# A change to a kernel

A Trainium2 kernel in raw Bass. Each change is traced through the code before it is run; then its result is given, and at the end why.

## The inputs

From the reference program:

~~~python
D_MODEL = 1024
BATCH = 1
SEQ = 512
DEPTH = 1
ATTN_HEADS = 8
HEAD_DIM = 64
ATTN_WIDTH = ATTN_HEADS * HEAD_DIM
MOBA_BLOCK = 256
MOBA_TOPK = 3
MOBA_QCHUNK = 128
REL_BUCKETS = 32
REL_MAX_DISTANCE = 2048
GMLP_WIDTH = D_MODEL // 2
GMLP_GROUPS = 8
GMLP_GROUP_DIM = GMLP_WIDTH // GMLP_GROUPS
GMLP_CHUNK = 128
PEER_HEADS = 8
PEER_NKEYS = 128
PEER_EXPERTS = PEER_NKEYS * PEER_NKEYS
PEER_QDIM = 128
PEER_HALF = PEER_QDIM // 2
PEER_TOPK = 16
PEER_TOKCHUNK = 128
IN_WIDTH = 3 * ATTN_WIDTH + 2 * GMLP_WIDTH + 2 * D_MODEL
NORM_EPS = 1e-6
NEG_INF = -1e30
kernel_name = "hybrid_moba_gmlp_peer_block"
_drawn_inputs = setup_inputs
def setup_inputs(seed: int = 0) -> dict:
    key = jax.random.key(seed)
    ks = jax.random.split(key, 24)
    f32 = jnp.float32
    L = DEPTH
    def nrm(k, shape, scale):
        return jax.random.normal(k, shape, f32) * scale
    return {
        "x": nrm(ks[0], (BATCH, SEQ, D_MODEL), 1.0),
        "c": nrm(ks[1], (BATCH, D_MODEL), 1.0),
        "ada_w": nrm(ks[2], (L, D_MODEL, 6 * D_MODEL), 0.5 * D_MODEL ** -0.5),
        "ada_b": nrm(ks[3], (L, 6 * D_MODEL), 0.02),
        "pre_g1": 1.0 + nrm(ks[4], (L, D_MODEL), 0.02),
        "post_g1": 1.0 + nrm(ks[5], (L, D_MODEL), 0.02),
        "w_in": nrm(ks[6], (L, D_MODEL, IN_WIDTH), D_MODEL ** -0.5),
        "gmlp_ln_g": 1.0 + nrm(ks[7], (L, GMLP_WIDTH), 0.02),
        "gmlp_ln_b": nrm(ks[8], (L, GMLP_WIDTH), 0.02),
        "gmlp_w_s": nrm(ks[9], (L, GMLP_GROUPS, GMLP_CHUNK, GMLP_CHUNK), GMLP_CHUNK ** -0.5),
        "gmlp_b_s": 1.0 + nrm(ks[10], (L, GMLP_GROUPS, GMLP_CHUNK), 0.02),
        "rel_bias": nrm(ks[11], (REL_BUCKETS, ATTN_HEADS), 0.5),
        "w_branch_attn": nrm(ks[12], (L, ATTN_WIDTH, D_MODEL), ATTN_WIDTH ** -0.5),
        "w_branch_gmlp": nrm(ks[13], (L, GMLP_WIDTH, D_MODEL), GMLP_WIDTH ** -0.5),
        "w_out": nrm(ks[14], (L, D_MODEL, D_MODEL), D_MODEL ** -0.5),
        "pre_g2": 1.0 + nrm(ks[15], (L, D_MODEL), 0.02),
        "post_g2": 1.0 + nrm(ks[16], (L, D_MODEL), 0.02),
        "peer_w_query": nrm(ks[17], (L, D_MODEL, PEER_HEADS * PEER_QDIM), D_MODEL ** -0.5),
        "peer_sub_keys": nrm(ks[18], (L, 2, PEER_NKEYS, PEER_HALF), PEER_HALF ** -0.5),
        "peer_u": nrm(ks[19], (L, PEER_EXPERTS, D_MODEL), D_MODEL ** -0.5),
        "peer_v": nrm(ks[20], (L, PEER_EXPERTS, D_MODEL), D_MODEL ** -0.5),
    }
def setup_inputs(seed=0):
    import zlib
    import numpy as np
    out = dict(_drawn_inputs(seed))
    spreads = {}
    factors = {'gmlp_ln_g': 3.466, 'gmlp_ln_b': 3.648, 'gmlp_b_s': 2.87, 'post_g2': 8.0}
    for name, (base, spread) in spreads.items():
        noise = np.random.default_rng([zlib.crc32(name.encode()), seed]).standard_normal(out[name].shape)
        drawn = base * np.exp(spread * noise) if base else spread * noise
        out[name] = jnp.asarray(drawn.astype(out[name].dtype))
    for name, factor in factors.items():
        out[name] = (out[name] * factor).astype(out[name].dtype)
    return out
~~~

## The kernel

This version passes the check below. Parts that the changes do not touch are left out, as marked.

~~~python
from contextlib import ExitStack
import math
import numpy as np
import concourse.bass as bass
from concourse import mybir
P = 128
D = 1024
S = 512
NT = S // P
KD = D // P
HALF = 512
H, DH = 8, 64
AW = H * DH
GW = D // 2
G, GD = 8, 64
BUCKETS, MAX_DIST = 32, 2048
PH, NK, QD = 8, 128, 128
# ... lines 18 to 31 left out
BLOCKS = [("in", b) for b in IN_ORDER] + [(kind, b) for kind in ("branch", "out") for b in range(2)]
# ... lines 33 to 43 left out
def jobs_of(p):
    (kind, b), q = PAIRS[p]
    if kind == "in":
# ... lines 47 to 55 left out
ROWS = GRP + XGRP
DT = NT - 1
EX = P // 2
# ... lines 59 to 64 stand in the diff
OWN, SPLIT = NT - 1, NT - 2
POOL_ROWS = 2
def bucket_onehot():
# ... lines 68 to 76 left out
    at = 4 + 2 * h if h < 4 else 8 + h
# ... lines 78 to 84 left out
def place(jobs, some):
    for n, job in enumerate(jobs):
        JOBS.setdefault(job, len(JOBS))
        b = some[n % len(some)]
        PLACES[job] = (b, _used[b])
        _used[b] += 1
# ... lines 91 to 96 left out
for _p in range(2, 20):
    place(begun([_p]), (LOW, HIGH)[_p // 4 % 2])
    if ada_behind(_p) is not None:
        place([("ada", ada_behind(_p))], (((HIGH, LOW)[_p // 4 % 2])[3 if _p % 4 == 3 else 2],))
place(begun(fillers(0, 2)), HIGH)
place([("mix", q) for q in range(4)] + [("s", 0, i) for i in range(NT)], LOW)
place([("gT", t) for t in range(NT)], LOW)
_n = 0
for _h in range(H):
    place([("s", _h + 1, i) for i in range(NT) if _h + 1 < H], [(_n + i) % 4 for i in range(4)])
    _n += NT if _h + 1 < H else 0
    place(begun(pairs_before(_h)), HIGH)
    place([("pT", _h, i) for i in range(NT)], [(_n + i) % 4 for i in range(4)])
    _n += NT
    place(begun(pairs_behind(_h)), HIGH)
    place([("pv", _h)], [_n % 4])
    _n += 1
place(begun(range(36, 38)), HIGH)
place(begun(range(38, 40)), LOW)
place(begun(range(40, 42)), HIGH)
place(begun(range(42, 44)), LOW)
_rest = [("mT", t, f) for t in range(NT) for f in range(2)] + [("y", t, f) for t in range(2) for f in range(2)] \
    + [("h2T", 0, f) for f in range(2)] + [("pq", 0, f) for f in range(2)] + [("sc", 0, q) for q in range(4)] \
    + [("y", 2, f) for f in range(2)] \
    + [("h2T", 1, f) for f in range(2)] + [("pq", 1, f) for f in range(2)] + [("sc", 1, q) for q in range(4)] \
    + [("y", 3, f) for f in range(2)] \
    + [("kT", 0)] + [("h2T", 2, f) for f in range(2)] + [("pq", 2, f) for f in range(2)] + [("h2T", 3, f) for f in range(2)]
# ... lines 124 to 130 stand in the diff
def build(nc, x, c, ada_w, ada_b, rows_g, w_in, ln_gb, w_s, b_s, rel, w_branch, w_out, w_query, keys,
  u_exp, u_by_key, v_exp, hot, ident_in, anti_in, out):
    bias_dram = nc.dram_tensor("bias_scratch", [H, 2 * S], F32, kind="Internal").ap()
    ctx = ExitStack()
    with ctx:
        def sb(name, shape, dt=F32):
            return ctx.enter_context(nc.sbuf_tensor(name, shape, dt))
        def sem(name):
            return ctx.enter_context(nc.semaphore(name))
        base_byte = -(-nc.sbuf_base // 64) * 64
        def at(name, kb, shape, dt=F32):
            t = nc.alloc_sbuf_tensor_at(name, shape, dt, offset=base_byte + int(kb * 1024))
            return t[tuple(slice(None) for _ in shape)]
# ... lines 144 to 187 left out
        h2T = at("h2T", 119.5, [P, KD, S])
# ... lines 189 to 215 left out
        h2_hi = at("h2_hi", split_at, [P, KD, DS], F32R)
        h2_lo = at("h2_lo", split_at + 10, [P, KD, DS], F32R)
        picksT = at("picksT", 178.5, [P, 3, DS])
        h2x = at("h2x", 203.5, [P, D])
        idx_by = at("idx_by", 182.25, [P, NK // GRP, ROWS], U32)
        ex_picks = at("ex_picks", 183, [P, 2, EX])
        gate_by = at("gate_by", 175.5, [P, NK // GRP, ROWS])
# ... lines 223 to 229 left out
        staged = [at("staged0", 35.5, [P, NK, P]), at("staged1", 99.5, [P, NK, P]), at("staged2", 67.5, [P, NK, EX])]
        u_raw = at("u_raw", 35.5, [P, STEP, KD, P])
        v_raw = at("v_raw", 51.5, [P, STEP, D])
        w_row = at("w_row", 131.5, [P, STEP, DS])
        u_hi = at("u_hi", 137.5, [P, 2, KD, P], F32R)
        u_lo = at("u_lo", 145.5, [P, 2, KD, P], F32R)
        v_hi = at("v_hi", 153.5, [P, 2, D], F32R)
        v_lo = at("v_lo", 161.5, [P, 2, D], F32R)
        gel = at("gel", 169.5, [P, 2, DS])
        gated = at("gated", 172.5, [P, 2, DS])
        g_both = at("g_both", 177, [P, 2, DS, 2], F32R)
# ... lines 241 to 246 stand in the diff
        y_parts = at("y_parts", 111.5, [P, D])
        junk3 = at("junk3", 115.5, [P, D])
# ... lines 249 to 252 left out
        def y_bank(t, f):
            return (banks[2 * t + f] if t < DT - 1 else banks[6 + f])[:, :]
# ... lines 255 to 268 left out
        ccol, ecol, scol = cols(164, KD), cols(172, KD), cols(180, KD)
# ... lines 270 to 275 left out
        banks = [ctx.enter_context(nc.psum_tensor(f"bank{i}", [P, HALF], F32)) for i in range(8)]
        bank_full = [sem(f"bank_full{i}") for i in range(8)]
        bank_free = [sem(f"bank_free{i}") for i in range(8)]
# ... lines 279 to 295 left out
        x_in = [sem(f"x_in{t}") for t in range(NT)]
        c_in, col_in, gains_in, ident_landed, ln_in, ws_in, bs_in = (
            sem(n) for n in ("c_in", "col_in", "gains_in", "ident_landed", "ln_in", "ws_in", "bs_in"))
        ada_b2_in = sem("ada_b2_in")
        ada_in = [[sem(f"ada_in{r}_{half}") for half in range(2)] for r in range(3)]
        hot_in, rel_in, rel_mask, bias_out, bias_in, keys_in = (
            sem(n) for n in ("hot_in", "rel_in", "rel_mask", "bias_out", "bias_in", "keys_in"))
        blk_in = [[sem(f"blk_in{r}_{half}") for half in range(2)] for r in range(RING)]
        w_hi_done, w_lo_done, pairs_used, h_scaled, h_hi_done, h_lo_done, xn_ready = (
            sem(n) for n in ("w_hi_done", "w_lo_done", "pairs_used", "h_scaled", "h_hi_done", "h_lo_done", "xn_ready"))
        ya_copied, ya_hi_done, ya_lo_done, yg_copied, yg_hi_done, yg_lo_done = (
            sem(n) for n in ("ya_copied", "ya_hi_done", "ya_lo_done", "yg_copied", "yg_hi_done", "yg_lo_done"))
        cond_exp, cond_ready, sq_ready, rstd_ready, pool_const, pool_chain, dve_chain = (
            sem(n) for n in ("cond_exp", "cond_ready", "sq_ready", "rstd_ready", "pool_const", "pool_chain",
                             "dve_chain"))
        v_var, v_rs, v_normed, ws_masked, yg_ready, max_ready, exp_ready, p_ready = (
            sem(n) for n in ("v_var", "v_rs", "v_normed", "ws_masked", "yg_ready", "max_ready",
                             "exp_ready", "p_ready"))
        merged, x_new, h2_ready, idx_ready = (sem(n) for n in ("merged", "x_new", "h2_ready", "idx_ready"))
        wq_in, expd_ready, h2_hi_done, h2_lo_done, picks_ready, hot1_act, hot2_pool, hots_dve, apart_done = (
            sem(n) for n in ("wq_in", "expd_ready", "h2_hi_done", "h2_lo_done", "picks_ready", "hot1_act",
                             "hot2_pool", "hots_dve", "apart_done"))
        w_full, w_staged, picks_copied = sem("w_full"), sem("w_staged"), sem("picks_copied")
        picked, merge_read, own_gelu_done = (
            sem(n) for n in ("picked", "merge_read", "own_gelu_done"))
        w_stored = [sem(f"w_stored{i}") for i in range(2)]
        x_saved, x_returned = sem("x_saved"), sem("x_returned")
        u_raw_in, v_raw_in, w_row_in = ([sem(f"{n}{q}") for q in range(STEP)]
                                        for n in ("u_raw_in", "v_raw_in", "w_row_in"))
        u_hi_done, u_lo_done, v_hi_done, v_lo_done, a_full, gel_done, gated_done, g_hi_done, g_lo_done, v_done = (
            sem(n) for n in ("u_hi_done", "u_lo_done", "v_hi_done", "v_lo_done", "a_full", "gel_done",
                             "gated_done", "g_hi_done", "g_lo_done", "v_done"))
        y_full, y_squared, y_normed = sem("y_full"), sem("y_squared"), sem("y_normed")
        h2x_in, ex_ready, ex_in, ex_placed = (sem(n) for n in ("h2x_in", "ex_ready", "ex_in", "ex_placed"))
        fold_ready, parts_copied, folded = sem("fold_ready"), sem("parts_copied"), sem("folded")
        idx_u_set, idx_v_set, u_rows_in, v_rows_in, u_rows_used, v_rows_used = (
# ... lines 332 to 337 stand in the diff
        w_dram = nc.dram_tensor("w_scratch", [P, NK, DS - EX], F32, kind="Internal").ap()
        x_dram = nc.dram_tensor("x_scratch", [S, D], F32, kind="Internal").ap()
# ... lines 340 to 347 stand in the diff
            def __getitem__(self, b):
                at_b = slice(b, b + 1) if isinstance(b, int) else bass.ds(b, 1)
# ... lines 350 to 356 stand in the diff
                multiplied(eng, jobs[-1])
            else:
# ... lines 359 to 372 left out
        def w_src(kind, b):
            return sources[kind][:, b * HALF:(b + 1) * HALF].rearrange("(k p) n -> p k n", p=P)
        block = ctx.enter_context(nc.Block())
        @block.sync
        def _(sp):
# ... lines 378 to 400 left out
            for t in range(NT):
                sp.dma_start(xr[:, t, :], x[0, t * P:(t + 1) * P, :]).then_inc(x_in[t], 16)
# ... lines 403 to 430 left out
            for t in range(NT):
                sp.dma_start(xr[:, t, :], x[0, t * P:(t + 1) * P, :]).then_inc(x_in[t], 16)
            multiplied(sp, *group("ba"), *group("bg"))
# ... lines 434 to 442 stand in the diff
                sp.wait_ge(w_staged, DS_GROUPS * t + hi // 4)
                sp.dma_start(w_dram[:, :, t * P + lo:t * P + hi], staged[t][:, :, lo:hi]).then_inc(signal, 16)
# ... lines 445 to 451 stand in the diff
            sp.wait_ge(picks_ready, SPLIT + 1)
            sp.wait_ge(ex_ready, 1)
            for half in range(2):
                rows, cut = slice(half * EX, (half + 1) * EX), slice(half * EX, (half + 1) * EX)
                sp.dma_start(ex_picks[rows, 0], starts[EX:P, cut]).then_inc(ex_in, 16)
                sp.dma_start(ex_picks[rows, 1], picks[SPLIT][EX:P, 2, cut]).then_inc(ex_in, 16)
# ... lines 458 to 480 stand in the diff
            sp.dma_start(out[0, OWN * P:(OWN + 1) * P, :], acc0).then_inc(out_stored, 16)
            for t in range(DT):
# ... lines 483 to 488 left out
        def _(pool):
# ... lines 490 to 527 left out
            def gather(n, part, table, rows, ix, ix_set, landed):
                slots = slice(part * PART, (part + 1) * PART)
                at_n = slice(n, n + 1) if isinstance(n, int) else bass.ds(n, 1)
                pool.tensor_copy(ix[:, slots], idx_by[:, at_n, slots].rearrange("p o s -> p (o s)")).then_inc(ix_set[part], 1)
                pool.wait_ge(ix_set[part], n + 1)
                pool.nop().then_inc(pool_passed, 1)
                for s in range(part * PART, (part + 1) * PART):
                    pool.indirect_dma_start(out=rows[s], out_offset=None, in_=table,
                                            in_offset=bass.IndirectOffsetOnAxis(ap=ix[:, s:s + 1], axis=0))\
                        .then_inc(landed[part], 16)
# ... lines 538 to 541 left out
            def gate_rows(n, g, to, token, some):
# ... lines 543 to 556 left out
                for j in some:
# ... lines 558 to 562 left out
            pool.wait_ge(h2_ready, NT)
# ... lines 564 to 566 left out
            with pool.Fori(EARLY // 4, ALL_GROUPS // 4) as m:
# ... lines 568 to 570 left out
            multiplied(pool, *group("h2T"))
            pool.wait_ge(idx_ready, 1)
            pool.wait_ge(w_stored[1], 32)
# ... lines 574 to 579 stand in the diff
                for part in range(2):
                    pool.wait_ge(u_rows_used[part], n + 1)
                    pool.nop().then_inc(pool_passed, 1)
                    gather_u(n + 1, part)
                for part in range(2):
                    pool.wait_ge(v_rows_used[part], n + 1)
                    pool.nop().then_inc(pool_passed, 1)
                    gather_v(n + 1, part)
            with pool.Fori(0, N_STEP - 1) as n:
# ... lines 589 to 599 left out
        def _(pe):
# ... lines 601 to 604 left out
            def full(last, *job):
                last.then_inc(bank_full[PLACES[job][0]], 1)
            def product(job, pairs):
                o = start(*job)
                for k, (a, b) in enumerate(pairs):
                    last = pe.matmul(o[:, :], a, b, start=(k == 0), stop=(k == len(pairs) - 1))
                full(last, *job)
            def transposes(job, blocks):
                o = start(*job)
                for k, a in enumerate(blocks):
                    last = pe.transpose(o[:, k * P:(k + 1) * P], a, ident[:, :])
# ... lines 616 to 630 left out
            def columns(b):
# ... lines 632 to 635 left out
                for j in range(4):
                    last = pe.matmul(o[:, j:j + 1], sums[:, n % 2, j * P:(j + 1) * P], ones[:, 0:1], start=True, stop=True)
                full(last, "col", b)
            def pair(p, some=range(4)):
                block, q = PAIRS[p]
                jobs, first, last_pair = jobs_of(p)
# ... lines 642 to 652 left out
                for j, job in enumerate(jobs):
# ... lines 654 to 657 left out
                    for c in range(2):
# ... lines 659 to 663 left out
                        for n, (a, b) in enumerate(terms):
                            last = pe.matmul(o[:, :], a, b, start=(first and c == 0 and n == 0),
# ... lines 666 to 668 left out
                if not last_pair and 3 in some:
                    last.then_inc(pairs_used, 1)
# ... lines 671 to 699 left out
            for q in range(4):
                o = start("mix", q)
                for e in range(2):
                    g = 2 * q + e
                    last = pe.matmul(o[:, e * 256:(e + 1) * 256], wsT[:, g, :], zv[:, :, g * GD:(g + 1) * GD],
# ... lines 705 to 713 left out
            for h in range(H):
# ... lines 715 to 729 left out
                for j in range(NT):
                    last = pe.matmul(o[r0:r0 + DH, j * P:S], va[:, j, h * DH:(h + 1) * DH],
# ... lines 732 to 750 left out
            def h2_across(t):
                pe.wait_ge(h2_ready, t + 1)
                for f in range(2):
                    transposes(("h2T", t, f), [h2[t][:, (4 * f + k) * P:(4 * f + k + 1) * P] for k in range(4)])
            def query(t, n):
                f, j = n // 4, n % 4
                o = start("pq", t, f) if j == 0 else bank("pq", t, f)
                for k in range(KD):
                    last = pe.matmul(o[:, j * P:(j + 1) * P], wq[:, f, k, j * P:(j + 1) * P],
# ... lines 760 to 762 left out
            def match_keys(t, some=range(4)):
                for f in sorted({q // 2 for q in some}):
                    stored(pe, ("pq", t, f))
                for q in some:
                    o = start("sc", t, q)
                    for e in range(2):
                        last = pe.matmul(o[:, e * 256:(e + 1) * 256], pqT[:, 2 * q + e, :], skb,
# ... lines 770 to 774 left out
            def across(t):
                h2_across(t)
                stored(pe, ("h2T", t, 0), ("h2T", t, 1))
# ... lines 778 to 795 left out
            stored(pe, *[j for j in JOBS if j not in BESIDE and JOBS[j] >= JOBS["h2T", 3, 1] - 7])
            def spread(g, place, ones, gates):
# ... lines 798 to 801 left out
                    pe.wait_ge(w_staged, g - 1)
                for j in range(4):
# ... lines 804 to 809 stand in the diff
                spread(g, g, first_hot1[g % 2], first_hot2[g % 2])
                if g < len(WITH_GROUP):
                    step, t, n = WITH_GROUP[g]
                    if step == "query":
# ... lines 814 to 819 stand in the diff
            stored(pe, ("kT", 1), ("kT", 2))
            with pe.Fori(EARLY // 4, ALL_GROUPS // 4) as m:
                for q in range(4):
                    pe.wait_ge(hots_dve, m * 4 + (q - (EARLY - 1)))
# ... lines 824 to 831 stand in the diff
                for k in range(KD):
                    pe.matmul(o, u_hi[:, r, k], h2_hi[:, k], start=(k == 0), stop=False)
# ... lines 834 to 840 stand in the diff
                both = g_both[:, r, DS - EX:DS].rearrange("p t a -> p (t a)")
                for f in range(2):
                    o, half = banks[2 * (DT - 1) + f][:, :], slice(f * HALF, (f + 1) * HALF)
                    pe.matmul(o, both, v_hi[:, r, half], start=is_first, stop=False)
                    last = pe.matmul(o, both, v_lo[:, r, half], start=False, stop=is_last)
                if is_last:
                    last.then_inc(y_full, 1)
                for t in range(DT - 1):
                    hi, lo = (g_both[:, r, t * P:(t + 1) * P, a] for a in range(2))
                    for f in range(2):
                        o, half = banks[2 * t + f][:, :], slice(f * HALF, (f + 1) * HALF)
                        pe.matmul(o, hi, v_hi[:, r, half], start=is_first, stop=False)
                        pe.matmul(o, hi, v_lo[:, r, half], start=False, stop=False)
                        last = pe.matmul(o, lo, v_hi[:, r, half], start=False, stop=is_last)
                    if is_last:
                        last.then_inc(y_full, 1)
                if not is_last:
                    last.then_inc(v_done, 1)
# ... lines 859 to 875 stand in the diff
            for f in range(2):
                half = slice(f * HALF, (f + 1) * HALF)
                pe.matmul(banks[6 + f][EX:P, :], fold[:, 1], acc_x[:, half], start=True, stop=True)
                pe.wait_ge(parts_copied, f + 1)
                pe.matmul(banks[6 + f][0:EX, :], fold[:, 0], y_parts[:, half], start=True, stop=True).then_inc(folded, 1)
        @block.scalar
        def _(act):
# ... lines 883 to 892 left out
            for t in range(NT):
                act.wait_ge(x_in[t], 16)
                squares(0, t, xr[:, t, :], junk)
            for f in range(2):
                o = take(act, "ext", f)
                act.activation(ext[:, f * HALF:(f + 1) * HALF], o[0:H, :], ACT.Copy).then_inc(free("ext", f), 1)
            for t in range(NT):
                act.wait_ge(rstd_ready, t + 1)
                act.activation(nat[:, t, :], xr[:, t, :], ACT.Copy, scale=rstd(0, t)).then_inc(xn_ready, 1)
            for t in range(NT):
                for f in range(2):
                    o = take(act, "xT", t, f)
                    act.activation(quads(xnT, t, f), four(o), ACT.Copy).then_inc(free("xT", t, f), 1)
            def high(p):
# ... lines 907 to 910 left out
                act.activation(w_hi[hi_slot(p)], ring[:, SLOT[block], 2 * q:2 * q + 2], ACT.Copy).then_inc(w_hi_done, 1)
            def rows_high(q):
                act.wait_ge(h_scaled, q + 1)
                act.activation(hT_hi[:, 2 * q:2 * q + 2], xnT[:, 2 * q:2 * q + 2], ACT.Copy).then_inc(h_hi_done, 1)
            def bias_rows(heads):
                for h in heads:
                    o = take(act, "bt", h)
                    act.activation(bias[:, h, :], o[:, :], ACT.Copy).then_inc(free("bt", h), 1)
            def out_of_banks(b):
                for j in range(4):
                    o = take(act, "in", b, j)
                    done = free("in", b, j)
                    if b == 0:
                        act.activation(qT[:, j, :], o[:, :], ACT.Copy, scale=DH ** -0.5).then_inc(done, 1)
                    elif b < 3:
                        act.activation((kT, va)[b - 1][:, j, :], o[:, :], ACT.Copy).then_inc(done, 1)
                    else:
                        act.activation((zu, zv)[b - 3][:, j, :], o[:, :], ACT.Gelu_apprx_tanh).then_inc(done, 1)
# ... lines 929 to 965 left out
            for h in range(H):
# ... lines 967 to 983 left out
                act.activation(ya_raw[r0:r0 + DH, h // 2, :], o[r0:r0 + DH, :], ACT.Copy).then_inc(free("pv", h), 1)
                if h < 4:
                    high(27 + 2 * h)
                if h % 2 == 1:
                    stored(act, ("pv", h - 1), ("pv", h))
                    act.activation(ya_hi[:, h // 2], ya_raw[:, h // 2], ACT.Copy).then_inc(ya_hi_done, 1)
                if h in (0, 2):
                    half = slice(h, h + 2)
                    stored(act, *group("gT"))
                    act.activation(yg_hi[:, half], yg_raw[:, half], ACT.Copy).then_inc(yg_hi_done, 1)
            for p in range(38, 44):
                high(p)
            for t in range(NT):
                for f in range(2):
# ... lines 998 to 1000 left out
                    act.activation(quads(mT, t, f), four(o), ACT.Copy, scale=0.5).then_inc(free("mT", t, f), 1)
# ... lines 1002 to 1025 left out
            def h2_across(t):
                for f in range(2):
                    o = take(act, "h2T", t, f)
                    act.activation(quads(h2T, t, f), four(o), ACT.Copy).then_inc(free("h2T", t, f), 1)
            def query(t, f):
# ... lines 1031 to 1033 left out
                act.activation(pqT[:, 4 * f:4 * f + 4, :], four(o), ACT.Copy).then_inc(free("pq", t, f), 1)
            def match_keys(t, some=range(4)):
# ... lines 1036 to 1039 left out
                for q in some:
                    o = take(act, "sc", t, q)
                    act.activation(scores[:, t % 2, 2 * q:2 * q + 2, :], o[:, :].rearrange("p (e k) -> p e k", e=2),
                                   ACT.Copy).then_inc(free("sc", t, q), 1)
# ... lines 1044 to 1068 left out
            def stage(g, r, t, at_token):
# ... lines 1070 to 1072 left out
                act.activation(staged[t][:, :, tokens], o, ACT.Copy).then_inc(w_staged, 1)
            def stages(t, lo, hi):
                with act.Fori(lo, hi) as m:
# ... lines 1076 to 1089 left out
            act.wait_ge(h2_ready, NT)
# ... lines 1091 to 1094 left out
            first_hots(0)
            first_hots(1)
            query(2, 1)
# ... lines 1098 to 1103 stand in the diff
                if step == "query" and n in (3, 7):
                    query(t, n // 4)
                elif step == "match":
# ... lines 1107 to 1112 left out
            act.activation(h2_hi, h2T[:, :, 0:DS], ACT.Copy).then_inc(h2_hi_done, 1)
# ... lines 1114 to 1118 left out
            act.wait_ge(ex_in, 64)
            multiplied(act, ("kT", 1), *group("pq"))
# ... lines 1121 to 1156 stand in the diff
            act.wait_ge(w_stored[1], 32)
            act.wait_ge(w_staged, ALL_GROUPS)
            u_high(0, 0)
# ... lines 1160 to 1178 stand in the diff
            act.wait_ge(y_full, 1)
            for f in range(2):
                act.activation(y_parts[:, f * HALF:(f + 1) * HALF], banks[2 * (DT - 1) + f][:, :], ACT.Copy)\
# ... lines 1182 to 1192 left out
        def _(dve):
# ... lines 1194 to 1206 left out
            dve.tensor_copy(gain1_col, o[:, 2 * KD:3 * KD]).then_inc(free("colT"), 1)
# ... lines 1208 to 1380 left out
            def x_step(t):
                dve.wait_ge(rstd_ready, NORM_NO[1, t])
                dve.wait_ge(x_in[t], 32)
                link(dve.scalar_tensor_tensor(nat[:, t, :], nat[:, t, :], rstd(1, t), mod(2), ALU.mult, ALU.mult))
                dve.tensor_tensor(xr[:, t, :], xr[:, t, :], nat[:, t, :], ALU.add).then_inc(x_new, 1)
            def h2_step(t):
# ... lines 1387 to 1389 left out
                dve.tensor_tensor(rows, rows, mod(3), ALU.add).then_inc(h2_ready, 1)
# ... lines 1391 to 1396 left out
            def pick(t):
                side = [scores[:, t % 2, n // 2, (n % 2) * NK:(n % 2 + 1) * NK] for n in range(2 * PH)]
                place, top_f = places_of(t)
# ... lines 1400 to 1463 left out
                first = starts.rearrange("p (h k) -> p h k", h=PH)
# ... lines 1465 to 1510 left out
            dve.wait_ge(h2_ready, 2)
# ... lines 1512 to 1525 left out
            dve.tensor_tensor(h2_lo, h2T[:, :, 0:DS], h2_hi.bitcast(F32), ALU.subtract).then_inc(h2_lo_done, 1)
            by_four = [picks[OWN][:, a].rearrange("p (n s) -> p n s", s=GRP) for a in range(3)]
            mine = (slice(0, 3, 2), slice(0, 2)), (slice(4, 6), slice(2, 4))
            for to, of in mine:
                ins = dve.scalar_tensor_tensor(idx_by[:, :, to], by_four[0][:, :, of], float(NK), by_four[1][:, :, of],
# ... lines 1531 to 1538 left out
            with dve.Fori(EARLY // 4, ALL_GROUPS // 4) as m:
                for r in range(4):
# ... lines 1541 to 1544 left out
                    for j in range(4 if r % 2 == 0 else 4 - POOL_ROWS):
                        token = bass.ds(m * 16 + (4 * r + j), 1)
                        ins = dve.tensor_scalar(hot2[r][:, j], lane, picksT[:, 1, token], picksT[:, 2, token],
# ... lines 1548 to 1582 stand in the diff
                rows_in = 16 * PART
                if q < 2:
                    dve.wait_ge(u_rows_in[part], n * rows_in + rows_in)
                    for s in slots:
                        ins = dve.scalar_tensor_tensor(u_rows[s], u_rows[s], 1.0, h2x if s in EXTRA else h2_own,
                                                       ALU.mult, ALU.mult, accum_out=dots[:, s:s + 1])
                    ins.then_inc(u_rows_used[part], 1)
                    return
                after_first = not isinstance(n, int) or n > 0
                if q == 2:
                    dve.wait_ge(own_gelu_done, n + 1)
                    if after_first:
                        dve.wait_ge(v_rows_used[1], n)
                    at_n = slice(n, n + 1) if isinstance(n, int) else bass.ds(n, 1)
                    dve.tensor_tensor(coef, dots_gelu, gate_by[:, at_n].rearrange("p o s -> p (o s)"), ALU.mult)\
                        .then_inc(coef_tick, 1)
                    dve.wait_ge(coef_tick, n + 1)
                dve.wait_ge(v_rows_in[part], n * rows_in + rows_in)
                for s in slots:
                    into = acc_x if s in EXTRA else acc0
                    if s == 1 and after_first:
                        dve.wait_ge(acc_tick, n * 4 - 1)
                    elif s == 1:
                        dve.wait_ge(ex_placed, 3)
                    elif s == 2:
                        dve.wait_ge(acc_tick, n * 4 + 1)
                    elif s == 3:
                        dve.wait_ge(acc_tick, n * 4 + 2)
                    elif s == 4:
                        dve.wait_ge(v_rows_used[0], n + 1)
                    elif s == 5:
                        dve.wait_ge(acc_tick, n * 4 + 4)
                    ins = dve.scalar_tensor_tensor(into, v_rows[s], coef[:, s:s + 1], into, ALU.mult, ALU.add)
                    ins.then_inc(v_rows_used[part] if s % PART == PART - 1 else acc_tick, 1)
            u_low(0, 0)
            u_low(1, 1)
            v_low(0, 0)
            dve.wait_ge(h2x_in, 32)
# ... lines 1621 to 1642 stand in the diff
            r = y_rstd[:, DT:DT + 1]
            link(dve.scalar_tensor_tensor(acc0, acc0, r, gate2, ALU.mult, ALU.mult))
            dve.tensor_tensor(acc0, x_back[:, OWN, :], acc0, ALU.add).then_inc(out_ready, 1)
# ... lines 1646 to 1654 left out
def kernel(x, c, ada_w, ada_b, pre_g1, post_g1, w_in, gmlp_ln_g, gmlp_ln_b, gmlp_w_s, gmlp_b_s, rel_bias,
# ... lines 1656 to 1660 left out
    keys = np.zeros((QD, 2 * NK), np.float32)
    for side in range(2):
        keys[side * half:(side + 1) * half, side * NK:(side + 1) * NK] = a(peer_sub_keys)[0, side].T
    arrays = {
        "x": a(x), "c": a(c)[0].reshape(KD, P).T, "ada_w": a(ada_w)[0], "ada_b": a(ada_b)[0],
# ... lines 1666 to 1681 left out
~~~

## The check

Each version is built for the chip and then run in the instruction-level simulator with its race detector on. The run must end, and the outputs must be finite and agree with the reference within bounds. A version can fail by a data race, a semaphore race, a deadlock, NaN or inf, wrong values, a read of memory that it has not written, or a refusal by the build. The simulator fills memory that was never written with NaN and refuses most reads of bytes that still belong to an earlier tile.

## Change 1, to the kernel above

~~~diff
--- before.py
+++ after.py
@@ -59,6 +59,19 @@
 DS = DT * P - EX
 STEP = 4
 N_STEP = NK // STEP
+RUN, AHEAD_AT = 16, 9
+N_RUN = NK // RUN
+def is_ahead(c):
+    return c % RUN == AHEAD_AT
+def computed(n, c):
+    runs, rest = divmod(c, RUN)
+    return n * (RUN - 1) + (runs * (RUN - 1) + rest - (rest > AHEAD_AT))
+def turn(n, c):
+    return n * (RUN // STEP) + (c // STEP + 1)
+def u_turn(n, c):
+    runs, rest = divmod(c, RUN)
+    fewer = int(rest % STEP == AHEAD_AT % STEP)
+    return n * (RUN // STEP - fewer) + (runs * (RUN // STEP - fewer) + rest // STEP + 1 - fewer * (rest > AHEAD_AT))
 CORNER = 4
 CANDS = CORNER * TOPK + (TOPK - CORNER) * CORNER
 EARLY = 28
@@ -124,7 +137,12 @@
 place(_rest, HIGH + LOW)
 BESIDE = [("sc", 2, q) for q in range(4)] + [("pq", 3, f) for f in range(2)] \
     + [("sc", 3, q) for q in range(4)] + [("kT", t) for t in range(1, DT)]
-place(BESIDE, range(6))
+place(BESIDE, range(4))
+AHEAD = [(k, part) for k in range(N_RUN) for part in range(4)]
+AHEAD_WITH = {}
+for _g in range(4, 28):
+    AHEAD_WITH[_g] = [AHEAD.pop(0) for _ in range(min(len(AHEAD), 1 if _g < 10 else 2))]
+AHEAD_OUT = {_g + 1: k for _g in AHEAD_WITH for k, part in AHEAD_WITH[_g] if part == 3}
 WITH_GROUP = [("match", 2, 0)] + [("query", 3, n) for n in range(PH)] + [("match", 3, 0)]
 NORMS = [(0, t) for t in range(NT)] + [(k, t) for t in range(NT) for k in (1, 2)]
 NORM_NO = {norm: n + 1 for n, norm in enumerate(NORMS)}
@@ -241,6 +259,9 @@
         u_rows = [at(f"u_rows{s}", 99.5 + 4 * s, [P, D]) for s in range(ROWS)]
         v_rows = [at(f"v_rows{s}", kb, [P, D]) for s, kb in enumerate((0, 4, 8, 12, 123.5, 127.5))]
         x_back = at("x_back", 35.5, [P, NT, D])
+        u_early = [at(f"u_early{s}", 4 * s, [P, KD, P]) for s in range(4)]
+        a_out = [at(f"a_out{s}", 28 + 1.25 * s, [P, DS]) for s in range(3)]
+        a_early = at("a_early", 32.5, [P, DS])
         acc_x = at("acc_x", 24, [P, D])
         fold = at("fold", 32, [P, 2, EX])
         y_out = at("y_out", 99.5, [P, DT, D])
@@ -332,6 +353,8 @@
             [sem(f"{n}{part}") for part in range(ROWS // PART)]
             for n in ("idx_u_set", "idx_v_set", "u_rows_in", "v_rows_in", "u_rows_used", "v_rows_used"))
         coef_tick, acc_tick = sem("coef_tick"), sem("acc_tick")
+        a_early_full, a_copied, a_saved, a_early_in = (
+            sem(n) for n in ("a_early_full", "a_copied", "a_saved", "a_early_in"))
         chunks_summed, mods_ready = sem("chunks_summed"), sem("mods_ready")
         out_ready, out_stored = sem("out_ready"), sem("out_stored")
         dve_tick, pool_passed, scores_read = sem("dve_tick"), sem("pool_passed"), sem("scores_read")
@@ -340,8 +363,6 @@
         DS_GROUPS = P // 4
         ALL_GROUPS = DS // 4
         v_rows_by = v_exp.rearrange("(i b) d -> b i d", b=NK)
-        def turn(j, q):
-            return j // STEP + 1
         class Blocks:
             def __init__(self, array, axis):
                 self.array, self.axis = array, axis
@@ -350,7 +371,10 @@
                 if self.axis == 0:
                     return self.array[at_b].rearrange("o p n -> (o p) n")
                 return self.array[:, at_b].rearrange("p o n -> p (o n)")
-        u_blocks, v_blocks, w_rows = Blocks(u_by_key, 0), Blocks(v_rows_by, 0), Blocks(w_dram, 1)
+        a_dram = nc.dram_tensor("a_scratch", [N_RUN, P, DS], F32, kind="Internal").ap()
+        u_blocks, v_blocks, w_rows, a_blocks = Blocks(u_by_key, 0), Blocks(v_rows_by, 0), Blocks(w_dram, 1), Blocks(a_dram, 0)
+        def early_landed(k):
+            return x_in[k % 4], 32 + 16 * (k // 4 + 1)
         def pair_done(eng, p):
             jobs, _, last = jobs_of(p)
             if last:
@@ -434,9 +458,20 @@
             for b in range(2):
                 sp.dma_start(wq[:, b], w_query[:, b * HALF:(b + 1) * HALF].rearrange("(k p) n -> p k n", p=P))\
                     .then_inc(wq_in, 16)
-            def load_experts(q, b):
+            def load_units(q, b):
                 sp.dma_start(u_raw[:, q].rearrange("p k e -> p (k e)"), u_blocks[b]).then_inc(u_raw_in[q], 16)
+            def load_values(q, b):
                 sp.dma_start(v_raw[:, q], v_blocks[b]).then_inc(v_raw_in[q], 16)
+            def load_ahead(k):
+                if k >= 4:
+                    sp.wait_ge(a_early_full, k - 3)
+                sp.dma_start(u_early[k % 4].rearrange("p k e -> p (k e)"), u_blocks[RUN * k + AHEAD_AT])\
+                    .then_inc(early_landed(k)[0], 16)
+            def save_ahead(k):
+                sp.wait_ge(a_copied, k + 1)
+                if k:
+                    sp.wait_ge(a_saved, 16 * k)
+                sp.dma_start(a_dram[k], a_out[k % 3]).then_inc(a_saved, 16)
             def load_gates(q, b):
                 sp.dma_start(w_row[:, q, 0:DS - EX], w_rows[b]).then_inc(w_row_in[q], 16)
             def store_gates(t, lo, hi, signal):
@@ -445,7 +480,16 @@
             sp.wait_ge(x_new, NT)
             for t in range(NT):
                 sp.dma_start(x_dram[t * P:(t + 1) * P, :], xr[:, t, :]).then_inc(x_saved, 16)
+            sp.wait_ge(x_saved, 16 * NT)
+            sp.wait_ge(h2_ready, NT)
+            for k in range(4):
+                load_ahead(k)
+            for k in range(4):
+                load_ahead(4 + k)
+                save_ahead(k)
             store_gates(0, 0, EX, w_stored[0])
+            for k in range(4, N_RUN):
+                save_ahead(k)
             sp.wait_ge(scores_read, NT)
             for half in range(2):
                 sp.dma_start(h2x[half * EX:(half + 1) * EX], h2[SPLIT][EX:P]).then_inc(h2x_in, 16)
@@ -458,23 +502,31 @@
             store_gates(0, EX, P, w_stored[0])
             sp.wait_ge(w_stored[0], 32)
             for q in range(STEP):
-                load_experts(q, q)
+                load_units(q, q)
+                load_values(q, q)
             store_gates(1, 0, EX, w_stored[1])
             store_gates(1, EX, P, w_stored[1])
             sp.wait_ge(w_stored[1], 32)
             for q in range(STEP):
                 load_gates(q, q)
-            def refill(n, q):
-                b = n * STEP + q
-                sp.wait_ge(u_lo_done, b + 1)
+            def refill(n, c):
+                b, q = n * RUN + c, c % STEP
+                sp.wait_ge(u_lo_done, computed(n, c + 1))
                 sp.wait_ge(v_lo_done, b + 1)
                 sp.wait_ge(gated_done, b + 1)
-                load_experts(q, b + STEP)
+                if is_ahead(c + STEP):
+                    sp.dma_start(a_early, a_blocks[n + (c + STEP) // RUN]).then_inc(a_early_in, 16)
+                else:
+                    load_units(q, b + STEP)
+                load_values(q, b + STEP)
                 load_gates(q, b + STEP)
-            with sp.Fori(0, N_STEP - 1) as n:
-                for q in range(STEP):
-                    refill(n, q)
-            sp.wait_ge(u_lo_done, NK)
+            sp.wait_ge(a_saved, 16 * N_RUN)
+            with sp.Fori(0, N_RUN - 1) as n:
+                for place in range(RUN):
+                    refill(n, place)
+            for place in range(RUN - STEP):
+                refill(N_RUN - 1, place)
+            sp.wait_ge(u_lo_done, computed(N_RUN, 0))
             for t in range(NT):
                 sp.dma_start(x_back[:, t, :], x_dram[t * P:(t + 1) * P, :]).then_inc(x_returned, 16)
             sp.wait_ge(out_ready, 1)
@@ -574,6 +626,7 @@
             for part in range(2):
                 gather_u(0, part)
             pool.wait_ge(x_saved, 16 * NT)
+            pool.wait_ge(a_early_full, N_RUN)
             for part in range(2):
                 gather_v(0, part)
             def next_rows(n):
@@ -804,6 +857,16 @@
                     last = pe.matmul(banks[6 + place % 2][:, j * P:(j + 1) * P], ones[:, j], gates[:, j],
                                      start=True, stop=True)
                 last.then_inc(w_full, 1)
+            def first_ahead(k, part):
+                o = banks[4 + k % 2][:, 0:DS]
+                if part == 0:
+                    pe.wait_ge(*early_landed(k))
+                    if k >= 2:
+                        pe.wait_ge(a_copied, k - 1)
+                for d in (2 * part, 2 * part + 1):
+                    last = pe.matmul(o, u_early[k % 4][:, d], h2T[:, d, 0:DS], start=(d == 0), stop=(d == KD - 1))
+                if part == 3:
+                    last.then_inc(a_early_full, 1)
             for g in range(EARLY):
                 pe.wait_ge(hot1_act, g + 1)
                 pe.wait_ge(hot2_pool, g + 1)
@@ -814,6 +877,8 @@
                         query(t, n)
                     else:
                         match_keys(t)
+                for k, part in AHEAD_WITH.get(g, []):
+                    first_ahead(k, part)
             pe.wait_ge(w_staged, EARLY)
             picks_across(1)
             picks_across(2)
@@ -824,8 +889,11 @@
                     if q % 2 == 1:
                         pe.wait_ge(hot2_pool, m * 2 + (EARLY // 2 + q // 2 + 1))
                     spread(m * 4 + q, q, hot1[q], hot2[q])
-            def first(j, r):
-                pe.wait_ge(u_lo_done, j + 1)
+            def first(n, c):
+                if is_ahead(c):
+                    return
+                j, r = n * RUN + c, c % 2
+                pe.wait_ge(u_lo_done, computed(n, c + 1))
                 if not isinstance(j, int) or j >= 2:
                     pe.wait_ge(gel_done, j - 1)
                 o = banks[6 + r][:, 0:DS]
@@ -834,7 +902,8 @@
                     pe.matmul(o, u_hi[:, r, k], h2_lo[:, k], start=False, stop=False)
                     last = pe.matmul(o, u_lo[:, r, k], h2_hi[:, k], start=False, stop=(k == KD - 1))
                 last.then_inc(a_full, 1)
-            def second(j, r):
+            def second(n, c):
+                j, r = n * RUN + c, c % 2
                 pe.wait_ge(v_lo_done, j + 1)
                 pe.wait_ge(g_lo_done, j + 1)
                 is_first, is_last = (isinstance(j, int) and j == n for n in (0, NK - 1))
@@ -859,17 +928,17 @@
             pe.wait_ge(w_staged, ALL_GROUPS)
             pe.wait_ge(h2_lo_done, 1)
             first(0, 0)
-            for q in range(STEP):
-                first(q + 1, (q + 1) % 2)
-                second(q, q % 2)
-            with pe.Fori(1, N_STEP - 1) as n:
-                for q in range(STEP):
-                    first(n * STEP + (q + 1), (q + 1) % 2)
-                    second(n * STEP + q, q % 2)
-            for b in range(NK - STEP, NK):
-                if b + 1 < NK:
-                    first(b + 1, (b + 1) % 2)
-                second(b, b % 2)
+            for c in range(RUN):
+                first(0, c + 1)
+                second(0, c)
+            with pe.Fori(1, N_RUN - 1) as n:
+                for c in range(RUN):
+                    first(n, c + 1)
+                    second(n, c)
+            for c in range(RUN):
+                if c + 1 < RUN:
+                    first(N_RUN - 1, c + 1)
+                second(N_RUN - 1, c)
             pe.wait_ge(fold_ready, 1)
             pe.wait_ge(gel_done, NK)
             pe.wait_ge(v_rows_used[1], N_STEP)
@@ -1098,6 +1167,12 @@
             h2_across(3)
             for g in range(EARLY):
                 stage(g, g % 2, 0, 4 * g)
+                if g in AHEAD_OUT:
+                    k = AHEAD_OUT[g]
+                    act.wait_ge(a_early_full, k + 1)
+                    if k >= 3:
+                        act.wait_ge(a_saved, 16 * (k - 2))
+                    act.activation(a_out[k % 3], banks[4 + k % 2][:, 0:DS], ACT.Copy).then_inc(a_copied, 1)
                 if g + 2 < EARLY:
                     first_hots(g + 2)
                 step, t, n = WITH_GROUP[g] if g < len(WITH_GROUP) else (None, 0, 0)
@@ -1121,36 +1196,43 @@
             stages(1, 0, DS_GROUPS // 2)
             act.wait_ge(w_stored[0], 32)
             stages(2, 0, (ALL_GROUPS - 2 * DS_GROUPS) // 2)
-            def u_high(j, q):
-                r = q % 2
-                act.wait_ge(u_raw_in[q], 16 * turn(j, q))
+            def u_high(n, c):
+                if is_ahead(c):
+                    return
+                j, q, r = n * RUN + c, c % STEP, c % 2
+                act.wait_ge(u_raw_in[q], 16 * u_turn(n, c))
                 if not isinstance(j, int) or j >= 2:
-                    act.wait_ge(a_full, j - 1)
+                    act.wait_ge(a_full, computed(n, c - 1))
                 act.activation(u_hi[:, r], u_raw[:, q], ACT.Copy).then_inc(u_hi_done, 1)
-            def v_high(j, q):
-                r = q % 2
-                act.wait_ge(v_raw_in[q], 16 * turn(j, q))
+            def v_high(n, c):
+                j, q, r = n * RUN + c, c % STEP, c % 2
+                act.wait_ge(v_raw_in[q], 16 * turn(n, c))
                 if not isinstance(j, int) or j >= 2:
                     act.wait_ge(v_done, j - 1)
                 act.activation(v_hi[:, r], v_raw[:, q], ACT.Copy).then_inc(v_hi_done, 1)
-            def half_gates(j, q):
+            def half_gates(n, c):
+                j, q = n * RUN + c, c % STEP
                 at_j = slice(j, j + 1) if isinstance(j, int) else bass.ds(j, 1)
                 act.activation(w_row[:, q, DS - EX:DS], staged[SPLIT][:, at_j].rearrange("p o t -> p (o t)"), ACT.Copy)
-            def block_step(b, q):
-                r = q % 2
-                act.wait_ge(a_full, b + 1)
+            def block_step(n, c):
+                b, r = n * RUN + c, c % 2
+                if is_ahead(c):
+                    act.wait_ge(a_early_in, n * 16 + 16)
+                else:
+                    act.wait_ge(a_full, computed(n, c + 1))
                 if not isinstance(b, int) or b >= 2:
                     act.wait_ge(gated_done, b - 1)
-                act.activation(gel[:, r], banks[6 + r][:, 0:DS], ACT.Gelu_apprx_tanh).then_inc(gel_done, 1)
+                act.activation(gel[:, r], a_early if is_ahead(c) else banks[6 + r][:, 0:DS], ACT.Gelu_apprx_tanh)\
+                    .then_inc(gel_done, 1)
                 if not isinstance(b, int) or b + 2 < NK:
-                    u_high(b + 2, (q + 2) % STEP)
+                    u_high(n, c + 2)
                 act.wait_ge(gated_done, b + 1)
                 if not isinstance(b, int) or b >= 2:
                     act.wait_ge(v_done, b - 1)
                 act.activation(g_both[:, r, :, 0], gated[:, r], ACT.Copy).then_inc(g_hi_done, 1)
                 if not isinstance(b, int) or b + 1 < NK:
-                    v_high(b + 1, (q + 1) % STEP)
-                    half_gates(b + 1, (q + 1) % STEP)
+                    v_high(n, c + 1)
+                    half_gates(n, c + 1)
             def own_gelu(n):
                 act.wait_ge(u_rows_used[1], n + 1)
                 act.activation(dots_gelu, dots, ACT.Gelu_apprx_tanh).then_inc(own_gelu_done, 1)
@@ -1160,19 +1242,15 @@
             u_high(1, 1)
             v_high(0, 0)
             half_gates(0, 0)
-            for q in range(STEP):
-                block_step(q, q)
-                if q == 1:
-                    own_gelu(0)
-            with act.Fori(1, N_STEP - 1) as n:
-                for q in range(STEP):
-                    block_step(n * STEP + q, q)
-                    if q == 1:
-                        own_gelu(n)
-            for q in range(STEP):
-                block_step(NK - STEP + q, q)
-                if q == 1:
-                    own_gelu(N_STEP - 1)
+            def run(n):
+                for c in range(RUN):
+                    block_step(n, c)
+                    if c % STEP == 1:
+                        own_gelu(n * (RUN // STEP) + c // STEP)
+            run(0)
+            with act.Fori(1, N_RUN - 1) as n:
+                run(n)
+            run(N_RUN - 1)
             act.wait_ge(v_rows_used[1], N_STEP)
             act.wait_ge(sq_ready, sq[0])
             act.activation(junk3, acc0, ACT.Square, accum_out=y_sq[:, 2 * DT:2 * DT + 1]).then_inc(y_squared, 1)
@@ -1548,35 +1626,39 @@
                                                 ALU.is_equal, ALU.mult)
                     ins.then_inc(hots_dve, 1)
             divide(3)
+            dve.wait_ge(a_saved, 16 * N_RUN)
             link(dve.memset(acc0, 0.0))
             dve.wait_ge(picks_ready, NT)
             for to, of in mine:
                 ins = dve.tensor_copy(gate_by[:, :, to], by_four[2][:, :, of])
             ins.then_inc(ex_placed, 1)
             dve.tensor_copy(gate_by[:, :, 1:4:2], by_two[1]).then_inc(ex_placed, 1)
-            def u_low(j, q):
-                r = q % 2
-                dve.wait_ge(u_hi_done, j + 1)
+            def u_low(n, c):
+                if is_ahead(c):
+                    return
+                q, r = c % STEP, c % 2
+                dve.wait_ge(u_hi_done, computed(n, c + 1))
                 dve.tensor_tensor(u_lo[:, r], u_raw[:, q], u_hi[:, r].bitcast(F32), ALU.subtract)\
                     .then_inc(u_lo_done, 1)
-            def v_low(j, q):
-                r = q % 2
+            def v_low(n, c):
+                j, q, r = n * RUN + c, c % STEP, c % 2
                 dve.wait_ge(v_hi_done, j + 1)
                 dve.tensor_tensor(v_lo[:, r], v_raw[:, q], v_hi[:, r].bitcast(F32), ALU.subtract)\
                     .then_inc(v_lo_done, 1)
-            def block_step(b, q):
-                r = q % 2
+            def block_step(n, c):
+                b, q, r = n * RUN + c, c % STEP, c % 2
                 dve.wait_ge(gel_done, b + 1)
-                dve.wait_ge(w_row_in[q], 16 * turn(b, q))
+                dve.wait_ge(w_row_in[q], 16 * turn(n, c))
                 dve.tensor_tensor(gated[:, r], gel[:, r], w_row[:, q], ALU.mult).then_inc(gated_done, 1)
                 if not isinstance(b, int) or b + 2 < NK:
-                    u_low(b + 2, (q + 2) % STEP)
+                    u_low(n, c + 2)
                 dve.wait_ge(g_hi_done, b + 1)
                 dve.tensor_tensor(g_both[:, r, :, 1], gated[:, r], g_both[:, r, :, 0].bitcast(F32), ALU.subtract)\
                     .then_inc(g_lo_done, 1)
-            def next_values(b, q):
+            def next_values(n, c):
+                b = n * RUN + c
                 if not isinstance(b, int) or b + 1 < NK:
-                    v_low(b + 1, (q + 1) % STEP)
+                    v_low(n, c + 1)
             def own(n, q):
                 part = q % 2
                 slots = range(part * PART, (part + 1) * PART)
@@ -1621,22 +1703,19 @@
             dve.wait_ge(ex_placed, 2)
             dve.wait_ge(w_full, ALL_GROUPS)
             dve.memset(acc_x, 0.0).then_inc(ex_placed, 1)
-            for q in range(STEP):
-                block_step(q, q)
-                own(0, q)
-                next_values(q, q)
+            def blocks(n, some):
+                for c in some:
+                    block_step(n, c)
+                    own(n * (RUN // STEP) + c // STEP, c % STEP)
+                    next_values(n, c)
+            blocks(0, range(STEP))
             two = ident.rearrange("p (t a) -> p t a", a=2)
             dve.tensor_tensor(fold[:, 0], two[:, :, 0], two[:, :, 1], ALU.add)
             dve.tensor_tensor(fold[:, 1], ident[:, 0:EX], ident[:, EX:P], ALU.add).then_inc(fold_ready, 1)
-            with dve.Fori(1, N_STEP - 1) as n:
-                for q in range(STEP):
-                    block_step(n * STEP + q, q)
-                    own(n, q)
-                    next_values(n * STEP + q, q)
-            for q in range(STEP):
-                block_step(NK - STEP + q, q)
-                own(N_STEP - 1, q)
-                next_values(NK - STEP + q, q)
+            blocks(0, range(STEP, RUN))
+            with dve.Fori(1, N_RUN - 1) as n:
+                blocks(n, range(RUN))
+            blocks(N_RUN - 1, range(RUN))
             dve.wait_ge(v_rows_used[1], N_STEP)
             dve.wait_ge(y_normed, 1)
             dve.wait_ge(x_returned, 16 * NT)
~~~

### Trace

1. The hunks, in order.
- Constants and helpers: `RUN, AHEAD_AT = 16, 9`, `N_RUN` = 8, and `computed`, `turn`, `u_turn`.
- `BESIDE` moves from six banks to four. `AHEAD`, `AHEAD_WITH` and `AHEAD_OUT` schedule early products.
- New SBUF: `u_early` at 0–16 KB, `a_out` at 28–31.75, `a_early` at 32.5–33.75.
- Four new semaphores, DRAM `a_scratch`, and reuse of `x_in` through `early_landed`.
- SP: `load_ahead`, `save_ahead`, and a `refill` over 16 places.
- Pool: one wait on `a_early_full` before `gather_v(0, ...)`.
- PE: `first_ahead` in banks 4/5; `first`/`second` take (n, c).
- ACT: copies to `a_out`; gelu reads `a_early` at c = 9.
- DVE: a wait on `a_saved`; `u_low` skips; loops regrouped.

2. Counts. `computed(0,9)` = 9, `computed(0,10)` = 10-1 = 9, `computed(0,11)` = 10, `computed(0,16)` = 15, `computed(0,17)` = 16, `computed(8,0)` = 120. With c = -1, divmod gives (-1, 15), so `computed(n,-1)` = 15n-15+14 = 15n-1, which is the number of computed blocks below 16n-1. `u_turn` for slot 1: c = 1 gives 1, c = 5 gives 2, c = 13 gives 4-1 = 3, c = 17 gives 3+1 = 4. Slot 1 is loaded for blocks 1, 5, 13, 17, so these agree. Slot 0 keeps four loads per run. `turn(n,16)` = 4n+5 is right for values and gates.

3. SP refills. Old total: 31*4 = 124. New: 7*16+12 = 124, the last being b = 123, loading 127. At c = 5, `is_ahead(9)` sends `a_blocks[n]` to `a_early`. At c = 9 the slot-1 units of block 13 are loaded after `u_lo_done >= 15n+9`, so block 5's raw data has been read by both ACT and DVE. Could the load of `a_early` overrun the previous run's gelu? The refill waits `gated_done >= 16n+6`, later than block 16(n-1)+9, whose gating followed its gelu. Closed. ACT waits `a_early_in >= 16n+16`, exactly n+1 loads.

4. `u_hi` reuse. For c = 11 ACT waits `a_full >= computed(n,10)` = 15n+9, covering block 8; slot 1 was last read by block 7. For c = 0 the count is 15n-1, covering block 16n-2. `u_lo` follows `u_hi_done` and inherits this. PE's `first` for block 10 runs before `second(9)`, needing `u_lo_done` 10 and `gel_done` 9: block 8's gelu, so bank 6 is free. For block 11, `gel_done >= 10` includes the gelu from `a_early`. ACT at 9 needs only the DMA, issued after block 5 was gated; no ring of waits appears.

5. Early schedule. Parts: g = 4..9 take one each (6), g = 10..22 take two each (26): 32 in all. Part 3 falls at g = 7, 10, 12, 14, 16, 18, 20, 22, so ACT copies at 8, 11, 13, 15, 17, 19, 21, 23, all below 28. k = 2 begins at g = 11 and waits `a_copied >= 1` (ACT at 8). k = 3 begins at 13 and waits for 2 (ACT at 11), which comes before `first_hots(13)` that PE already needed. Each bank's earlier product has been copied before it is written again.

6. SP against that schedule. `load_ahead(4)` waits `a_early_full` 1 and `save_ahead(0)` waits `a_copied` 1; `load_ahead(7)` follows save 2 (ACT at 13) and PE wants it at g = 21. `store_gates(0, 0, EX)` waits `w_staged` 16, reached at ACT g = 15; save 4 then comes after the copy at 17. ACT's copy k = 7 at g = 23 waits `a_saved >= 80`, saves 0 to 4. Save 4 needs only the copy at 17. No cycle. Slot k%3 is reused after save k-3. Only one save is in flight, since each waits `a_saved` 16k.

7. `x_in` reuse: previous total 32, then 48 and 64. Load k+4 is issued after `a_early_full >= k+1`, and PE reached that through its wait for 48. One DMA in flight per semaphore, as the Trainium skill's DMA page asks. DVE's wait for 32 precedes `x_new`, which SP has waited for.

8. PSUM. Are banks 4/5 idle at g = 4? PE calls `stored` on the last eight `_rest` jobs, one in each of eight banks. `BESIDE` now gives sc2 banks 0–3, pq3 0, 1, sc3 2, 3, 0, 1, kT1 2, kT2 3. New wait: pq(3,0) at g = 1 needs sc(2,0) copied, done by ACT at g = 0 once DVE has read old scores of tile 0. Groups of tile 0 already need tile 0's picks, so this is met. sc3 at g = 9 needs pq3 copied at g = 4 and 8, and the match waits for that anyway. The PSUM page's zero-region rule is respected: one group at a time is open in bank 4 or 5, while spreads use 6/7. Later `second` uses 4/5 after PE waited `w_staged` 28, past all eight copies on ACT's ordered queue.

9. Is `h2T` intact while `first_ahead` reads it? `staged1` spans 99.5–163.5 and covers it, but ACT waits `multiplied(act, ("kT", 1), ...)` before `stages(1, ...)`, and kT1 follows the whole g loop on PE, where the TensorE page says matmuls complete in program order. `u_rows5` at 119.5 is behind `w_stored[1]`, later still. All h2T tiles were stored before the loop. The operands are F32 with matching layouts; the output is 320 columns, 1280 bytes in one bank.

10. SBUF at 0–16: `v_rows` 0–3 share it and gather_v waits `a_early_full` 8. The loads wait for `x_saved` and `h2_ready`. The address of `xr` is left out; the old `x_saved` wait before gather_v fits it being there. The DVE wait on `a_saved` before `memset(acc0)` fits acc0 lying at 28. `acc_x` ends at 28 and `fold` ends at 32.5; neither overlaps. Other tenants of 28–33.75 are not printed.

11. DRAM order: SP waits `a_saved` 128 before refills read `a_dram`. Final `x_back` covers `u_raw`, and 120 `u_lo_done` covers all its uses.

12. Regrouped loops: `own(n*4 + c//4, c%4)` yields 0..127 in step with Pool; ints 1..3 in run 0 have `after_first` true. `fold` is still built after block 3. The loop name `place` is local to SP.

13. The riskiest new access is `a_out`/`a_early` in a region whose earlier tenants are partly unprinted; for `a_out`, the printed closing line is `dve.wait_ge(a_saved, 16 * N_RUN)`. Counts and orders all agree, so the forecast is a pass, with residual doubt on those addresses.

Verdict before the run: it passes the check (chance of passing: 80 in 100).

### Result

The version deadlocked.

~~~text
DeadlockException: Deadlock detected!
simulate(): machine quiescent with 42 timeline(s) still parked — deadlock:
  core 0 I-1268: parked on SemWait { wait: SyncWait { sync_type: semaphore, id: 237, ant_name: Some("u_rows_used0"), wait_mode: sem_ge_reg, wait_value: None, wait_reg: Some("Pool_tmp_1265") }, receive_overhead_ns: 8 }
  core 0 I-3885: parked on SemWait { wait: SyncWait { sync_type: semaphore, id: 210, ant_name: Some("u_lo_done"), wait_mode: sem_ge_imm, wait_value: Some(2), wait_reg: None }, receive_overhead_ns: 29 }
~~~

## Trying a fix

Of 42 parked timelines the message prints two. I-3885 waits for `u_lo_done` of 2: in the printed code that is PE in `first(0, 1)`, since `computed(0, 2)` is 2. The change redefined `u_high` and `u_low` from (block, slot) to (run, place), but left their prologue calls `u_high(1, 1)` and `u_low(1, 1)`. These now name block 17. ACT waits for `u_raw_in[1]` of 16 * `u_turn(1, 1)` = 64, while only the first load has landed; later loads need gated blocks. DVE waits for `u_hi_done` of `computed(1, 2)` = 17. Nothing prepares block 1. Pool's wait on `u_rows_used0` follows from the parked DVE. Both calls must name run 0, place 1. The other prologue calls pass (0, 0), which means block 0 either way.

~~~diff
--- before.py
+++ after.py
@@ -1240,5 +1240,5 @@
             act.wait_ge(w_staged, ALL_GROUPS)
             u_high(0, 0)
-            u_high(1, 1)
+            u_high(0, 1)
             v_high(0, 0)
             half_gates(0, 0)
@@ -1698,5 +1698,5 @@
                     ins.then_inc(v_rows_used[part] if s % PART == PART - 1 else acc_tick, 1)
             u_low(0, 0)
-            u_low(1, 1)
+            u_low(0, 1)
             v_low(0, 0)
             dve.wait_ge(h2x_in, 32)
~~~

ACT now waits for `u_raw_in[1]` of 16 and DVE for `u_hi_done` of 2, so `u_lo_done` reaches 2 and PE passes `first(0, 1)`. Later calls advance by place and their counts agree across the runs, block 9 included. The patch adds no memory or increment. What remains is what the deadlock hid: the steady loops, and unprinted tenants beneath `a_early`. Those weigh less than the clear cure. Chance of passing: 87 in 100.

The patched version passed the check.

The run confirms that the two calls alone let the check finish; the patched version was not run on a chip. The patch cures the fault and adds no wait. It gives up nothing of the change: the early products and the sixteen-place runs stay. The forecast's doubt about the steady loops and the unprinted tenants did not turn into a failure in the simulator. The printed code shows no other call to mend.

## Why change 1 failed

The deciding rule comes from the code: a wait whose missing increments come only after work that itself depends on that wait never ends. Before the change the first argument was the block itself, so (1, 1) named block 1 in slot 1, which the prefetch had already loaded. A chip would hang too; the Trainium skill's page on debugging hangs names unsatisfiable semaphore waits as a cause.

The trace in hindsight. No step visited the prologue calls. Step 4 checked `u_hi` reuse inside the loops at c = 11 and c = 0 and concluded "no ring of waits appears". Step 13 said "Counts and orders all agree". It was assumed that every caller matched the new (n, c) signature.

The printed code showed otherwise. The ACT hunk keeps `u_high(1, 1)` as a context line under the redefined function, and the kernel prints `u_low(1, 1)` just before `v_low(0, 0)`. Evaluating the new helpers at n = 1, c = 1 would have exposed thresholds that no prologue can meet. Calls with (0, 0) hide the mistake, because they mean the same under both signatures. The patched version differs from the failing one only in those two calls.

Step 12 is loose as well: `own` receives n from 0 to 31 with q from 0 to 3. The 128 calls are right, but n does not run to 127. The schedule counts of steps 2 and 5 stand on a recount.

To carry over. When a change redefines what a helper's positional arguments mean, evaluate every remaining call, prologue calls on unchanged lines included, and compare its wait thresholds with the increments that can arrive without that wait having passed.
